# A change to a kernel

A Trainium2 kernel in raw Bass. Each change is traced through the code before it is run; then its result is given, and at the end why.

## The inputs

From the reference program:

~~~python
D_MODEL = 2048
BATCH = 1
SEQ = 512
DEPTH = 2
CHUNK = 64
Q_BLOCK = 128
HEAD_DIM = 128
N_H = (D_MODEL // 2) // HEAD_DIM
BRANCH_WIDTH = N_H * HEAD_DIM
A_LEFT_CHUNKS = 8
A_BAND = (A_LEFT_CHUNKS + 1) * CHUNK
REL_CLIP = 128
D_QK_DIM = HEAD_DIM // 2
D_V_DIM = HEAD_DIM
ROPE_THETA = 500000.0
ROPE_DIM = D_QK_DIM // 4
EPS = 1e-6
N_EVEN = (DEPTH + 1) // 2
N_ODD = DEPTH // 2
EVEN_SIZES = [BRANCH_WIDTH] * 8
ODD_SIZES = [BRANCH_WIDTH] * 4 + [N_H] + [N_H * D_QK_DIM] * 4 + [BRANCH_WIDTH] * 2
EVEN_IN = sum(EVEN_SIZES)
ODD_IN = sum(ODD_SIZES)
kernel_name = "hybrid_chunk_streaming_encoder"
_drawn_inputs = setup_inputs
def setup_inputs(seed: int = 0) -> dict:
    key = jax.random.key(seed)
    ks = jax.random.split(key, 20)
    f32 = jnp.float32
    x = jax.random.normal(ks[0], (BATCH, SEQ, D_MODEL), f32)
    offset = jax.random.randint(ks[1], (BATCH, 1), 0, 64) * CHUNK
    positions = (offset + jnp.arange(SEQ, dtype=jnp.int32)[None, :]).astype(jnp.int32)
    return {
        "x": x,
        "positions": positions,
        "even_w_in": jax.random.normal(ks[2], (N_EVEN, D_MODEL, EVEN_IN), f32) * D_MODEL ** -0.5,
        "even_rel_bias": jax.random.normal(ks[3], (N_EVEN, N_H, 2 * REL_CLIP + 1), f32) * 0.5,
        "even_w_out": jax.random.normal(ks[4], (N_EVEN, 2 * BRANCH_WIDTH, D_MODEL), f32) * (2 * BRANCH_WIDTH) ** -0.5,
        "even_norm_pre": 1.0 + 0.05 * jax.random.normal(ks[5], (N_EVEN, D_MODEL), f32),
        "even_norm_post": 1.0 + 0.05 * jax.random.normal(ks[6], (N_EVEN, D_MODEL), f32),
        "odd_w_in": jax.random.normal(ks[7], (N_ODD, D_MODEL, ODD_IN), f32) * D_MODEL ** -0.5,
        "odd_forget_bias": jax.random.uniform(ks[8], (N_ODD, N_H), f32, 1.0, 5.0),
        "odd_lambda_q1": 0.1 * jax.random.normal(ks[9], (N_ODD, D_QK_DIM), f32),
        "odd_lambda_k1": 0.1 * jax.random.normal(ks[10], (N_ODD, D_QK_DIM), f32),
        "odd_lambda_q2": 0.1 * jax.random.normal(ks[11], (N_ODD, D_QK_DIM), f32),
        "odd_lambda_k2": 0.1 * jax.random.normal(ks[12], (N_ODD, D_QK_DIM), f32),
        "odd_subln": 1.0 + 0.05 * jax.random.normal(ks[13], (N_ODD, D_V_DIM), f32),
        "odd_w_out": jax.random.normal(ks[14], (N_ODD, 2 * BRANCH_WIDTH, D_MODEL), f32) * (2 * BRANCH_WIDTH) ** -0.5,
        "odd_norm_pre": 1.0 + 0.05 * jax.random.normal(ks[15], (N_ODD, D_MODEL), f32),
        "odd_norm_post": 1.0 + 0.05 * jax.random.normal(ks[16], (N_ODD, D_MODEL), f32),
    }
def setup_inputs(seed=0):
    import zlib
    import numpy as np
    out = dict(_drawn_inputs(seed))
    spreads = {}
    factors = {'odd_lambda_q1': 25.637,
     'odd_lambda_k1': 44.706,
     'odd_lambda_q2': 8.0,
     'odd_lambda_k2': 8.0}
    for name, (base, spread) in spreads.items():
        noise = np.random.default_rng([zlib.crc32(name.encode()), seed]).standard_normal(out[name].shape)
        drawn = base * np.exp(spread * noise) if base else spread * noise
        out[name] = __import__('jax').numpy.asarray(drawn.astype(out[name].dtype))
    for name, factor in factors.items():
        out[name] = (out[name] * factor).astype(out[name].dtype)
    return out
~~~

## The kernel

This version passes the check below. Parts that the changes do not touch are left out, as marked.

~~~python
import math
from collections import namedtuple
from contextlib import ExitStack
import concourse.bass as bass
import numpy as np
from concourse import mybir
F32 = mybir.dt.float32
F32R = mybir.dt.float32r
I32 = mybir.dt.int32
ALU = mybir.AluOpType
ACT = mybir.ActivationFunctionType
P = 128
SEQ = 512
D = 2048
HEADS = 8
CHUNK = 64
KT = D // P
TT = SEQ // P
WIDTH = HEADS * P
CLIP = 128
EPS = 1e-6
ROUND = 1.5 * 2.0 ** 23
PI_DOWN = float(np.nextafter(np.float32(math.pi), np.float32(0)))
ROPE_STEPS = 13
LAMBDA_INIT = 0.8 - 0.6 * math.exp(-0.3)
ROPE_DIM, ROPE_THETA, DQK = 16, 500000.0, 64
MASKED = -1e30
SLOTS = 16
UNIT_KT = 4
W_RING = 8
RAW_RING = 4
AHEAD = 6
LAYER_UNITS = (2 * HEADS + 4) * SLOTS
ALL_UNITS = 2 * LAYER_UNITS
OFF = [0, 128, 384, 768]
SCORES = 1280
T_START = {"A": 5, "B": 7, "C": 5, "D": 7}
C_COL, C_ID, C_MEAN, C_MC = 0, 4, 132, 260
C_STAGED = C_MC + P
C_MA, C_MB, C_ALL = C_STAGED, C_STAGED + SEQ, C_STAGED + 2 * SEQ
SQ_SCALE = 2.0 ** -8
SQ_CLIP = 2e19
MS_LIMIT = float(np.float32(2.0 ** 128 * SQ_SCALE ** 2 / P))
H_PARTS = ((1,) * TT, (1,) * (TT - 1) + (4,))
D_COLS = 4 * WIDTH + HEADS
def two_pi_parts():
    parts, rest = [], 2 * math.pi
    for _ in range(3):
        scale = 2.0 ** (7 - math.floor(math.log2(rest)))
        parts.append(math.floor(rest * scale) / scale)
        rest -= parts[-1]
    return parts + [rest]
TWO_PI = two_pi_parts()
Head = namedtuple("Head", "layer i second")
def heads_split(n):
    return {0: (1, 2, 3), SLOTS - 1: (SLOTS - 1,)}.get(n, (n + 3,) if n + 3 < SLOTS - 1 else ())
def is_first(h, layer=0):
    return isinstance(h.i, int) and h == (layer, 0, 0)
def first_turn(kd, out_now):
    return T_START[kd] - (1 if out_now and kd == "D" else 0)
def kind(h):
    return "ABCD"[2 * h.layer + h.second]
# ... lines 63 to 80 left out
def build(nc, x, positions, even_w_in, even_rel_bias, even_w_out, even_norm_pre, even_norm_post,
          odd_w_in, odd_forget_bias, lq1, lk1, lq2, lk2, odd_subln, odd_w_out, odd_norm_pre, odd_norm_post,
          consts, out):
    ctx = ExitStack()
    with ctx:
        def sb(name, shape, dt=F32):
            return ctx.enter_context(nc.sbuf_tensor(name, shape, dt))
        def sem(name):
            return ctx.enter_context(nc.semaphore(name))
        class Tally:
            def __init__(self, name, A, B, C, D):
                self.sem, self.n = sem(name), (A, B, C, D)
            def at(self, h, n=0):
                a, b = self.n[2 * h.layer:2 * h.layer + 2]
                base = HEADS * (self.n[0] + self.n[1]) if h.layer else 0
                if a == b:
                    return (2 * h.i + h.second) * a + (base + n)
                return h.i * (a + b) + (base + (a if h.second else 0) + n)
        def wait(eng, s, value):
            if not (isinstance(value, int) and value <= 0):
                eng.wait_ge(s, value)
        UH = sb("UH", [P, KT, SEQ], F32R)
        UL = sb("UL", [P, KT, SEQ], F32R)
        Y = sb("Y", [P, KT * SEQ])
        heads_out = Y[:, :].rearrange("p (k s) -> p k s", k=KT)
        stream = Y[:, :].rearrange("p (t d) -> p t d", t=TT)
        WH = sb("WH", [P, W_RING, SEQ], F32R)
        WL = sb("WL", [P, W_RING, SEQ], F32R)
        RAW = sb("RAW", [P, RAW_RING, 2 * SEQ])
        scratch = sb("scratch", [P, 7168])
        Pa, Pb, Pc = (scratch[:, n * SCORES:(n + 1) * SCORES] for n in range(3))
        vT, gT, gate, rot, rot2 = (scratch[:, 3 * SCORES + n * SEQ:3 * SCORES + (n + 1) * SEQ] for n in range(5))
        sq, rnorm = Pc[:, 0:SEQ], Pc[:, SEQ:2 * SEQ]
        gpre = scratch[:, 0:D]
        hbuf = [scratch[:, D * (n + 1):D * (n + 2)] for n in range(2)]
        gpost = [scratch[:, 3 * D + n * SEQ:3 * D + (n + 1) * SEQ] for n in range(2)]
        ring_end = RAW[:, 2:4, :].rearrange("p s n -> p (s n)")
        residual = [[hbuf[0], hbuf[1], ring_end, hbuf[0]], hbuf + [scratch[:, 0:D], ring_end]]
        u_tile = [[stream[:, 0, :], stream[:, 1, :], hbuf[0], hbuf[1]],
                  [hbuf[1], ring_end, hbuf[1], hbuf[0]]]
        ang, turns, other = (hbuf[0][:, n * SEQ:(n + 1) * SEQ] for n in range(3))
        qH, qL, kH, kL = (sb(n, [P, SEQ], F32R) for n in ("qH", "qL", "kH", "kL"))
        vH, vL = (sb(n, [P, SEQ], F32R) for n in ("vH", "vL"))
        PTH, PTL = (sb(n, [P, 2, SEQ], F32R) for n in ("PTH", "PTL"))
        CR = sb("CR", [P, C_STAGED], F32R)
        mask_a, mask_b = sb("mask_a", [P, SEQ]), sb("mask_b", [P, SEQ])
        ident = sb("ident", [P, P])
        ccol = sb("ccol", [P, 4])
        COS, SIN = sb("COS", [P, SEQ]), sb("SIN", [P, SEQ])
        addend = sb("addend", [P, SEQ])
        bias_rows = scratch[0:HEADS, 3 * D:3 * D + 3 * P]
        bias_in = scratch[0:HEADS, 3 * D + 3 * P:3 * D + 3 * P + 2 * CLIP + 1]
        z_both, z, z_low, soft, cum_rows = (scratch[0:n * HEADS, c * SEQ:(c + 1) * SEQ]
                                            for n, c in ((2, 0), (1, 0), (1, 1), (1, 2), (1, 3)))
        staged = ring_end[:, 0:C_STAGED]
        subln = sb("subln", [P, 1])
        fbias = sb("fbias", [HEADS, 1])
        lam_in = sb("lam_in", [P, 4, DQK])
        lam = sb("lam", [P, 4])
        wf_raw = sb("wf_raw", [P, KT, HEADS])
        wf = sb("wf", [P, KT, 2 * HEADS], F32R)
        wfH, wfL = wf[:, :, 0:HEADS], wf[:, :, HEADS:2 * HEADS]
        mx, nmx, rsum, rinv = (sb(n, [P, 2, TT]) for n in ("mx", "nmx", "rsum", "rinv"))
        warm = sb("warm", [P, 3])
        ss = sb("ss", [P, TT, 4])
        ssum, sroot, rstd = (sb(n, [P, 4, TT]) for n in ("ssum", "sroot", "rstd"))
        banks = ctx.enter_context(nc.psum_tensor("banks", [P, 8, SEQ], F32))
        bank = [banks[:, n, :] for n in range(8)]
        S_tile = [bank[4][:, 256:384], bank[4][:, 0:256], bank[3][:, 0:384], bank[2][:, :]]
        BANK_TILES = [(0, 1), (2,), (3,)]
        OUT = bank[7]
        bias_scratch = nc.dram_tensor("bias_scratch", [HEADS, 3 * P], F32, kind="Internal").ap()
        bias_tiles = nc.dram_tensor("bias_tiles", [HEADS, P, 2 * P], F32, kind="Internal").ap()
        cum_dram = nc.dram_tensor("cum_dram", [HEADS, SEQ], F32, kind="Internal").ap()
        h_mid = nc.dram_tensor("h_mid", [SEQ, D], F32, kind="Internal").ap()
        raw_in = [sem(f"raw_in{n}") for n in range(RAW_RING)]
        past_wait_sp = sem("past_wait_sp")
        w_hi, w_lo, w_used = sem("w_hi"), sem("w_lo"), sem("w_used")
        x_in = [sem(f"x_in{t}") for t in range(TT)]
        bias_loaded, bias_masked = Tally("bias_loaded", 16, 0, 0, 0), Tally("bias_masked", 1, 0, 0, 0)
# ... lines 161 to 167 left out
        vt_out, v_turned = Tally("vt_out", 1, 1, 1, 1), Tally("v_turned", 1, 1, 1, 1)
        g_out, gate_step = Tally("g_out", 2, 2, 2, 2), Tally("gate_step", 3, 3, 3, 3)
        qk_done, sc_out = Tally("qk_done", 3, 3, 3, 6), Tally("sc_out", 3, 3, 3, 6)
        negmax, exped = Tally("negmax", 4, 0, 4, 8), Tally("exped", 4, 1, 4, 8)
        sp_act, sp_dve = Tally("softplus_act", 0, 3, 0, 0), Tally("softplus_dve", 0, 6, 0, 0)
        inv = Tally("inv", 1, 0, 1, 2)
        p_half = Tally("p_half", 0, 0, 0, 4)
        p_ready = Tally("p_ready", 4, 0, 4, 4)
        p_turned, pt_hi, pt_split = (Tally(n, 4, 4, 4, 4) for n in ("p_turned", "pt_hi", "pt_split"))
        pv_done, y_ready = Tally("pv_done", 4, 4, 4, 4), Tally("y_ready", 1, 1, 1, 1)
        sq_act, sq_lo, ms_done = Tally("sq_act", 0, 0, 0, 2), Tally("sq_lo", 0, 0, 0, 1), Tally("ms_done", 0, 0, 0, 1)
        rn_act, sg = Tally("rn_act", 0, 0, 0, 1), Tally("scaled_gate", 0, 0, 0, 3)
        clipped = Tally("clipped", 0, 0, 0, 1)
        z_moved, cum_saved, cum_loaded = sem("z_moved"), sem("cum_saved"), Tally("cum_loaded", 0, 0, 16, 0)
        y_hi, y_lo = sem("y_hi"), sem("y_lo")
        o_done, o_out = sem("o_done"), sem("o_out")
        h_in = [sem(f"h_in{t}") for t in range(TT)]
        gpre_in, gpost_in = sem("gpre_in"), [sem("gpost_in0"), sem("gpost_in1")]
        o_taken = sem("o_taken")
        norm_v, norm_a = sem("norm_v"), sem("norm_a")
        u_turned, u_hi, u_lo = (sem(n) for n in ("u_turned", "u_hi", "u_lo"))
        u_scaled, h_new, gained = ([sem(f"{n}{t}") for t in range(TT)] for n in ("u_scaled", "h_new", "gained"))
        out_saved, warmed = sem("out_saved"), sem("warmed")
        h_saved = [sem(f"h_saved{t}") for t in range(TT)]
        bias_v, bias_saved, bias_tiled = sem("bias_v"), sem("bias_saved"), sem("bias_tiled")
        rope_v, rope_a = sem("rope_v"), sem("rope_a")
        lam_v, lam_a = sem("lam_v"), sem("lam_a")
        addend_zeroed, copied = sem("addend_zeroed"), sem("copied")
        bias_row_in, past_wait_pool = sem("bias_row_in"), sem("past_wait_pool")
        past_wait_dve = sem("past_wait_dve")
        maxed0 = Tally("maxed0", 1, 0, 1, 2)
        w_in = [w[0].rearrange("(k p) n -> p k n", p=P) for w in (even_w_in, odd_w_in)]
        w_out = [w[0].rearrange("(k p) n -> p k n", p=P) for w in (even_w_out, odd_w_out)]
        def steps(*names):
            return {step: n + 1 for n, step in enumerate(names)}
        a_count = steps(*[(step, 0, t) for t in range(TT) for step in ("square", "root")],
                        ("root", 1, 0), ("root", 1, 1), ("square", 2, 0), ("root", 2, 0), ("root", 1, 2),
                        ("square", 2, 1), ("root", 2, 1), ("square", 2, 2), ("root", 2, 2), ("root", 1, 3),
                        ("square", 2, 3), ("root", 2, 3), *[("root", 3, t) for t in range(TT)])
        v_count = steps(*[("inverse", 0, t) for t in range(TT)],
                        ("sum", 1, 0), ("inverse", 1, 0), ("sum", 1, 1), ("inverse", 1, 1), ("inverse", 2, 0),
                        ("sum", 1, 2), ("inverse", 1, 2), ("inverse", 2, 1),
                        ("sum", 1, 3), ("inverse", 1, 3), ("inverse", 2, 2), ("inverse", 2, 3),
                        *[(step, 3, t) for t in range(TT) for step in ("sum", "inverse")])
        wf_hi, wf_lo, f_done, f_v, f_a = (sem(n) for n in ("wf_hi", "wf_lo", "f_done", "f_v", "f_a"))
        POOL_TILES = (2, 3)
        def turn_bank(stage, t, c):
            return bank[c + (4 * (t % 2) if stage == 0 else 0)]
        def unit0(h):
            return (2 * h.i + h.second) * SLOTS + h.layer * LAYER_UNITS
        def unit0_out(layer, j):
            return SLOTS * j + (layer * LAYER_UNITS + 2 * HEADS * SLOTS)
        def windows(eng, layer, window, out_window):
            window(Head(layer, 0, 0), None)
            window(Head(layer, 0, 1), Head(layer, 0, 0))
            with eng.Fori(1, HEADS) as i:
                window(Head(layer, i, 0), Head(layer, i - 1, 1))
                window(Head(layer, i, 1), Head(layer, i, 0))
            out_window(layer, 0, Head(layer, HEADS - 1, 1))
            for j in range(1, TT):
                out_window(layer, j, None)
        block = ctx.enter_context(nc.Block())
        @block.sync
        def _(sp):
            first = C_ID + P
            sp.dma_start(staged[:, 0:first], consts[:, 0:first]).then_inc(c_in, 16)
            sp.dma_start(stream[:, 0, :], x[0, 0:P, :]).then_inc(x_in[0], 16)
            sp.dma_start(gpre, even_norm_pre[0:1, :].to_broadcast([P, D])).then_inc(gpre_in, 16)
            for t in range(1, TT):
                sp.dma_start(stream[:, t, :], x[0, t * P:(t + 1) * P, :]).then_inc(x_in[t], 16)
            sp.dma_start(staged[:, first:C_STAGED], consts[:, first:C_STAGED]).then_inc(c_rest_in, 16)
            def load(slot, value, parts):
                if isinstance(value, int):
                    wait(sp, w_lo, value)
                else:
                    value = sp.to_reg(value)
                    sp.wait_ge(w_lo, value)
                    sp.sem_inc(past_wait_sp, 1)
                for dst, src in parts:
                    sp.dma_start(dst, src).then_inc(raw_in[slot], 16)
            def load_gain(layer, j):
                g = (even_norm_post, odd_norm_post)[layer]
                sp.dma_start(gpost[j % 2], g[0:1, j * SEQ:(j + 1) * SEQ].to_broadcast([P, SEQ])
                             ).then_inc(gpost_in[j % 2], 16)
            def load_residual(layer, t):
                src = (x[0], h_mid)[layer]
                sp.dma_start(residual[layer][t], src[t * P:(t + 1) * P, :]).then_inc(h_in[t], 16)
            def save_h(t):
                sp.wait_ge(h_new[t], 1)
                sp.dma_start(h_mid[t * P:(t + 1) * P, :], stream[:, t, :]).then_inc(h_saved[t], 16)
            def between_layers():
                sp.wait_ge(w_lo, unit0(Head(1, 0, 0)))
                load_residual(0, 2)
                sp.wait_ge(h_new[0], 1)
                load_residual(0, 3)
                for t in range(3):
                    save_h(t)
                sp.wait_ge(u_turned, 4 * (TT + 2))
            def load_block(h, c, cols):
                for half in range(2):
                    m = 2 * c + half
                    if m == 2 and is_first(h, 1):
                        between_layers()
                    if m == 4 and is_first(h, 1):
                        save_h(3)
                    if m == 2 and is_first(h):
                        sp.wait_ge(c_copied, 1)
                    dst = RAW[:, m % RAW_RING, :].rearrange("p (k n) -> p k n", k=2 * UNIT_KT)
                    k0, at, parts = half * 2 * UNIT_KT, 0, []
                    for col, n in cols:
                        parts.append((dst[:, :, at:at + n], w_in[h.layer][:, k0:k0 + 2 * UNIT_KT, bass.ds(col, n)]))
                        at += n
                    load(m % RAW_RING, unit0(h) + (2 * m + 2 - 2 * RAW_RING), parts)
            def load_pair(layer, i):
                for second in range(2):
                    h = Head(layer, i, second)
                    for c in range(4):
                        if kind(h) != "D":
                            cols = [(i * P + (4 * second + c) * WIDTH, P)]
                        elif c < 2:
                            cols = [(i * DQK + (D_COLS + (2 * c + n) * HEADS * DQK), DQK) for n in range(2)]
                        else:
                            cols = [(i * P + (D_COLS + 4 * HEADS * DQK + (c - 2) * WIDTH), P)]
                        load_block(h, c, cols)
            def load_out(layer, j):
                for m in range(SLOTS // 2):
                    if j == 1 and m == 5:
                        last = Head(layer, HEADS - 1, 1)
                        sp.wait_ge(y_ready.sem, y_ready.at(last, 1))
                        load_gain(layer, 0)
                        load_gain(layer, 1)
                        if layer:
                            for t in range(3):
                                sp.wait_ge(h_saved[t], 16)
                                load_residual(1, t)
                        else:
                            load_residual(0, 0)
                            load_residual(0, 1)
                            sp.dma_start(gpre, odd_norm_pre[0:1, :].to_broadcast([P, D])).then_inc(gpre_in, 16)
                    if j >= 2 and m == 2:
                        sp.wait_ge(o_taken, TT * (layer * TT + j - 1))
                        load_gain(layer, j)
                    load(m % RAW_RING, unit0_out(layer, j) + (2 * m + 2 - 2 * RAW_RING),
                         [(RAW[:, m % RAW_RING, :].rearrange("p (k n) -> p k n", k=2),
                           w_out[layer][:, 2 * m:2 * m + 2, j * SEQ:(j + 1) * SEQ])])
            for layer in range(2):
                load_pair(layer, 0)
                with sp.Fori(1, HEADS) as i:
                    load_pair(layer, i)
                for j in range(TT):
                    load_out(layer, j)
            sp.wait_ge(w_lo, 2 * LAYER_UNITS)
            sp.wait_ge(h_saved[3], 16)
            load_residual(1, 3)
            for t in range(TT):
                n = D // H_PARTS[1][t]
                for part in range(H_PARTS[1][t]):
                    sp.wait_ge(h_new[t], 1 + part + 1)
                    cols = slice(part * n, (part + 1) * n)
                    sp.dma_start(out[0, t * P:(t + 1) * P, cols], stream[:, t, cols]).then_inc(out_saved, 16)
            sp.wait_ge(out_saved, 16 * sum(H_PARTS[1]))
        @block.gpsimd
        def _(pool):
            def times_gain(layer, t):
                if layer:
                    pool.wait_ge(h_new[t], 1)
                else:
                    pool.wait_ge(x_in[t], 16)
                pool.wait_ge(gpre_in, 16 * (layer + 1))
                if layer and t == 2:
                    pool.wait_ge(u_turned, 4 * (TT + 1))
                nc.gpsimd.tensor_tensor(u_tile[layer][t], stream[:, t, :], gpre, ALU.mult).then_inc(gained[t], 1)
            for t in POOL_TILES:
                times_gain(0, t)
            pool.dma_start(mask_a[:, :], consts[:, C_MA:C_MA + SEQ]).then_inc(masks_in, 16)
            pool.dma_start(mask_b[:, :], consts[:, C_MB:C_MB + SEQ]).then_inc(masks_in, 16)
            pool.dma_start(bias_in[:, :], even_rel_bias[0]).then_inc(bias_row_in, 16)
            pool.wait_ge(bias_v, 2)
            pool.dma_start(bias_scratch, bias_rows[:, :]).then_inc(bias_saved, 16)
            pool.wait_ge(bias_saved, 16)
            toeplitz = bass.AP(tensor=bias_scratch.tensor, offset=bias_scratch.offset + P - 1,
                               ap=[[3 * P, HEADS], [-1, P], [1, 2 * P]])
            pool.dma_start(bias_tiles, toeplitz).then_inc(bias_tiled, 16)
            for n, vector in enumerate((lq1, lk1, lq2, lk2)):
                pool.dma_start(lam_in[:, n, :], vector[0:1, :].to_broadcast([P, DQK])).then_inc(small_in, 16)
            pool.dma_start(COS[:, :].bitcast(I32), positions[0:1, :].to_broadcast([P, SEQ])).then_inc(small_in, 16)
            with nc.allow_non_contiguous_dma(reason="small, once"):
                pool.dma_start(fbias[:, :], odd_forget_bias[0, :].rearrange("(p a) -> p a", a=1)).then_inc(small_in, 16)
                pool.dma_start(subln[:, :], odd_subln[0, :].rearrange("(p a) -> p a", a=1)).then_inc(small_in, 16)
                pool.dma_start(wf_raw[:, :, :], w_in[1][:, :, 4 * WIDTH:4 * WIDTH + HEADS]).then_inc(small_in, 16)
            pool.wait_ge(bias_tiled, 16)
            pool.wait_ge(addend_zeroed, 1)
            def load_bias(i):
                if isinstance(i, int):
                    wait(pool, negmax.sem, negmax.at(Head(0, i, 0)))
                else:
                    value = pool.to_reg(negmax.at(Head(0, i, 0)))
                    pool.wait_ge(negmax.sem, value)
                    pool.sem_inc(past_wait_pool, 1)
                pool.dma_start(addend[:, 2 * P:4 * P], bias_tiles[bass.ds(i, 1), :, :].rearrange("a p n -> (a p) n")
                               ).then_inc(bias_loaded.sem, 16)
            load_bias(0)
            with pool.Fori(1, HEADS) as i:
                load_bias(i)
            for t in POOL_TILES:
                times_gain(1, t)
            pool.wait_ge(f_v, 1)
# ... lines 375 to 378 left out
            def load_cum(i):
                value = negmax.at(Head(1, i, 0))
                if isinstance(i, int):
                    pool.wait_ge(negmax.sem, value)
                else:
                    value = pool.to_reg(value)
                    pool.wait_ge(negmax.sem, value)
                    pool.sem_inc(past_wait_pool, 1)
                pool.dma_start(addend[:, :], cum_dram[bass.ds(i, 1), :].to_broadcast([P, SEQ])
                               ).then_inc(cum_loaded.sem, 16)
# ... lines 389 to 394 left out
        def _(pe):
            def product(acc, lhs, rhs, start, stop):
                for n, (a, b) in enumerate(((0, 0), (0, 1), (1, 0))):
                    last = nc.tensor.matmul(acc, lhs[a], rhs[b], start=start and n == 0, stop=stop and n == 2)
                return last
            def turn(stage, t):
                pe.wait_ge(u_scaled[t], stage + 1)
                before = (t - 1 if stage else t - 2)
                for c in range(4):
                    if before >= 0:
                        pe.wait_ge(u_lo, 4 * (stage * TT + before) + c + 1)
                    for k in range(4):
                        kt = 4 * c + k
                        last = nc.tensor.transpose(turn_bank(stage, t, c)[:, k * P:(k + 1) * P],
                                                   u_tile[stage][t][:, kt * P:(kt + 1) * P], ident[:, :])
                    last.then_inc(u_turned, 1)
            def forget(half):
                if half == 0:
                    pe.wait_ge(o_out, TT * TT)
                pe.wait_ge(u_lo, 4 * (TT + 2 * half + 2))
                cols = slice(half * 2 * P, (half + 1) * 2 * P)
                for kt in range(KT):
                    nc.tensor.matmul(bank[7][0:2 * HEADS, cols], wf[:, kt, :], UH[:, kt, cols], start=kt == 0,
                                     stop=False)
                    last = nc.tensor.matmul(bank[7][0:HEADS, cols], wfH[:, kt, :], UL[:, kt, cols], start=False,
                                            stop=kt == KT - 1)
                if half:
                    last.then_inc(f_done, 1)
            def unit(h, n):
                c, part = divmod(n, 4)
                acc = bank[c % 2]
                if part == 0:
                    rotated = kind(h) == "D"
                    for s, v in (((vt_out, vt_out.at(h)),), ((g_out, g_out.at(h)),),
                                 ((rot_raw, rot_raw.at(h, 1)) if rotated else (q_split, q_split.at(h, 1)),),
                                 ((rot_raw, rot_raw.at(h, 2)) if rotated else (k_split, k_split.at(h, 1)),))[c]:
                        wait(pe, s.sem, v)
                pe.wait_ge(w_lo, unit0(h) + (n + 1))
                for j in range(UNIT_KT):
                    kt, slot, cols = part * UNIT_KT + j, n % W_RING, slice(j * P, (j + 1) * P)
# ... lines 435 to 469 left out
            def times_v(h, kt):
                if kt == 0:
                    wait(pe, y_ready.sem, y_ready.at(h))
                pe.wait_ge(pt_split.sem, pt_split.at(h, kt + 1))
                cols, n = slice(kt * P, (kt + 1) * P), SEQ - kt * P
                product(OUT[:, kt * P:SEQ], (vH[:, cols], vL[:, cols]),
                        (PTH[:, kt % 2, 0:n], PTL[:, kt % 2, 0:n]), kt == 0, kt == TT - 1).then_inc(pv_done.sem, 1)
# ... lines 477 to 492 left out
            def prepare(h, n, att):
                if n == 14:
                    pe.wait_ge(vt_out.sem, vt_out.at(h, 1))
                    if att:
                        pe.wait_ge(pt_split.sem, pt_split.at(att, 4))
                    for t in range(TT):
                        last = nc.tensor.transpose(bank[6][:, t * P:(t + 1) * P], vT[:, t * P:(t + 1) * P], ident[:, :])
                    last.then_inc(v_turned.sem, 1)
            def window(h, att):
                for n in range(SLOTS):
                    if att:
                        attend(att, n)
                    prepare(h, n, att)
                    unit(h, n)
            def out_window(layer, j, att):
                for n in range(SLOTS):
# ... lines 509 to 511 left out
                    if j == TT - 1 and n >= SLOTS // 2:
                        continue
                    pe.wait_ge(w_lo, unit0_out(layer, j) + (n + 1))
                    for t in range(TT):
                        if n == 0 and att:
                            pe.wait_ge((vt_out, g_out, sc_out, sc_out)[t].sem,
                                       (vt_out, g_out, sc_out, sc_out)[t].at(Head(layer, HEADS, 0)))
                        elif n == 0 and j >= 2:
                            pe.wait_ge(o_out, TT * (layer * TT + j - 2) + t + 1)
# ... lines 521 to 528 left out
                for t in range(TT):
                    cols = slice(t * P, (t + 1) * P)
                    for n in range(SLOTS // 2, SLOTS):
                        if t == 0:
                            pe.wait_ge(w_lo, unit0_out(layer, j) + (n + 1))
                        last = product(bank[4 * (j % 2) + t], (UH[:, n, cols], UL[:, n, cols]),
                                       (WH[:, n % W_RING, :], WL[:, n % W_RING, :]), False, n == SLOTS - 1)
# ... lines 536 to 551 left out
        def _(act):
            def run(done, out_, in_, func, **kw):
                nc.scalar.activation(out_, in_, func, **kw).then_inc(done, 1)
            def split_unit(u, n, ring_value):
                slot, m = n % W_RING, (n % SLOTS) // 2
                act.wait_ge(raw_in[m % RAW_RING], ring_value)
                wait(act, w_used, u + (1 - W_RING))
                half = n % 2
                run(w_hi, WH[:, slot, :], RAW[:, m % RAW_RING, half * SEQ:(half + 1) * SEQ], ACT.Copy)
            def loaded(h, m):
                before = 2 * 16 * 2 * HEADS + 2 * 16 * TT
                own = 16 * (m // RAW_RING + 1)
                if h.layer == 0:
                    return (2 * h.i + h.second) * 32 + own
                if h.second:
                    return h.i * 80 + (before + 32 + own + 16)
                return h.i * 80 + (before + own)
            def loaded_out(layer, j, m):
                before = (2 * 16 * 2 * HEADS + 2 * 16 * TT + 80 * HEADS) if layer else 2 * 16 * 2 * HEADS
                return j * 32 + (before + 16 * (m // RAW_RING + 1))
            def split(n, here, after):
                ahead = n + AHEAD
                place, which = (here, ahead) if ahead < SLOTS else (after, ahead - SLOTS)
                if place is None:
                    return
                if isinstance(place, Head):
                    split_unit(unit0(place) + which, which, loaded(place, which // 2))
                else:
                    layer, j = place
                    split_unit(unit0_out(layer, j) + which, which, loaded_out(layer, j, which // 2))
            def following(h):
                if not h.second:
                    return Head(h.layer, h.i, 1)
                if isinstance(h.i, int) and h.i == HEADS - 1:
                    return (h.layer, 0)
                return Head(h.layer, h.i + 1, 0)
            def pre_norm(layer, t):
                norm = 2 * layer
                run(norm_a, UL[:, :, t * P:(t + 1) * P], stream[:, t, :].rearrange("p (k n) -> p k n", k=KT), ACT.Square,
                    accum_out=ssum[:, norm, t:t + 1])
                act.wait_ge(norm_a, a_count["square", norm, t])
                run(norm_a, sroot[:, norm, t:t + 1], ssum[:, norm, t:t + 1], ACT.Sqrt, scale=1.0 / D, bias=ccol[:, 2:3])
            def post_norm(layer, t):
                norm = 2 * layer + 1
                act.wait_ge(norm_v, v_count["sum", norm, t])
                run(norm_a, sroot[:, norm, t:t + 1], ssum[:, norm, t:t + 1], ACT.Sqrt, scale=1.0 / D, bias=ccol[:, 2:3])
            def turned_hi(stage, t):
                for c in range(4):
                    act.wait_ge(u_turned, 4 * (stage * TT + t) + c + 1)
                    run(u_hi, UH[:, 4 * c:4 * c + 4, t * P:(t + 1) * P],
                        turn_bank(stage, t, c).rearrange("p (k n) -> p k n", k=4), ACT.Copy)
            def attend(h, n, out_now=False):
                kd = kind(h)
                if n == 0:
                    act.wait_ge(w_used, unit0(h) + SLOTS)
                    wait(act, y_ready.sem, y_ready.at(h))
                    run(g_out.sem, gT, bank[1][:, :], ACT.Copy)
# ... lines 609 to 641 left out
            def prepare(h, n):
                rotated = kind(h) == "D"
                for c, (hi, high) in enumerate(((q_hi, qH), (k_hi, kH))):
                    scale = (1.0 if c else DQK ** -0.5 if rotated else P ** -0.5)
                    if n == 4 * c + 4:
                        act.wait_ge(w_used, unit0(h) + 4 * (c + 1))
                        if rotated:
                            if c:
# ... lines 650 to 660 left out
                if n == 12:
                    act.wait_ge(w_used, unit0(h) + 12)
                    wait(act, v_turned.sem, v_turned.at(h))
                    run(vt_out.sem, vT, bank[0][:, :], ACT.Copy)
# ... lines 665 to 677 left out
                        run(f_a, soft, soft, ACT.Exp, scale=-1.0)
                        act.wait_ge(f_a, 2)
                        run(f_a, soft, soft, ACT.Ln, bias=1.0)
                    if is_first(h) and n == 12:
                        for k, table in enumerate((COS, SIN)):
                            act.wait_ge(rope_v, ROPE_STEPS)
                            run(rope_a, table[:, :], (turns, ang)[k], ACT.Sin)
                    if is_first(h) and n == 14:
                        act.wait_ge(lam_v, 3)
                        run(lam_a, lam[:, 0:2], lam[:, 0:2], ACT.Exp)
                        act.wait_ge(small_in, 16 * 8)
                        run(wf_hi, wfH, wf_raw[:, :, :], ACT.Copy)
                    split(n, h, following(h))
            def result(layer, j, t):
                act.wait_ge(o_taken, TT * (layer * TT + j) + t + 1)
                run(o_out, bank[4 * (j % 2) + t], bank[4 * (j % 2) + t], ACT.Square, accum_out=ss[:, t, j:j + 1])
            def split_head(layer, kt):
                h = Head(layer, kt % HEADS, kt // HEADS)
                act.wait_ge(y_ready.sem, y_ready.at(h, 1))
                run(y_hi, UH[:, kt, :], heads_out[:, kt, :], ACT.Copy)
            def out_window(layer, j, att):
                for n in range(SLOTS):
                    if att:
                        if n == 0:
                            act.wait_ge(w_used, unit0_out(layer, 0))
                            split_head(layer, 0)
                        attend(att, n, True)
                        for kt in heads_split(n):
                            split_head(layer, kt)
                    elif 2 <= n < 2 + TT:
                        result(layer, j - 1, n - 2)
                    if j == TT - 1 and n == 8:
                        run(warmed, warm[:, layer:layer + 1], ccol[:, 2:3], ACT.Sqrt)
                    if j < TT - 1 or n + AHEAD < SLOTS:
                        split(n, (layer, j), (layer, j + 1))
                    elif n % 2 == 0:
                        result(layer, j, n // 2 - 5)
                    else:
                        t = n // 2 - 5
                        post_norm(layer, t)
                        if t and layer == 0:
                            pre(t - 1)
            def pre(t):
                act.wait_ge(h_new[t], 1)
                pre_norm(1, t)
            act.wait_ge(copied, 2)
            run(warmed, warm[:, 2:3], ccol[:, 2:3], ACT.Sqrt)
            act.wait_ge(x_in[0], 16)
            pre_norm(0, 0)
            for t in range(1, TT):
                act.wait_ge(x_in[t], 16)
                pre_norm(0, t)
                turned_hi(0, t - 1)
            act.wait_ge(c_in, 16)
            act.wait_ge(c_rest_in, 16)
            run(c_copied, CR[:, :], staged, ACT.Copy)
            turned_hi(0, TT - 1)
            for n in range(AHEAD):
                split_unit(n, n, loaded(Head(0, 0, 0), n // 2))
            windows(act, 0, window, out_window)
            pre(2)
            result(0, 3, 3)
            turned_hi(1, 0)
            post_norm(0, 3)
            turned_hi(1, 1)
            for n in range(2):
                split_unit(LAYER_UNITS + n, n, loaded(Head(1, 0, 0), n // 2))
            pre(3)
            turned_hi(1, 2)
            turned_hi(1, 3)
            for n in range(2, AHEAD):
                split_unit(LAYER_UNITS + n, n, loaded(Head(1, 0, 0), n // 2))
            windows(act, 1, window, out_window)
            result(1, 3, 3)
            post_norm(1, 3)
        @block.vector
        def _(dve):
            def past_wait():
                dve.sem_inc(past_wait_dve, 1)
            def sub(done, out_, a, b):
                nc.vector.tensor_tensor(out_, a, b, ALU.subtract).then_inc(done, 1)
            def split_unit(u, n):
                slot, m, half = n % W_RING, (n % SLOTS) // 2, n % 2
                dve.wait_ge(w_hi, u + 1)
                sub(w_lo, WL[:, slot, :], RAW[:, m % RAW_RING, half * SEQ:(half + 1) * SEQ], WH[:, slot, :].bitcast(F32))
            def split(n, here, after):
                ahead = n + AHEAD
                place, which = (here, ahead) if ahead < SLOTS else (after, ahead - SLOTS)
                if place is None:
                    return
                u = unit0(place) if isinstance(place, Head) else unit0_out(*place)
                split_unit(u + which, which)
            def following(h):
                if not h.second:
                    return Head(h.layer, h.i, 1)
                if isinstance(h.i, int) and h.i == HEADS - 1:
                    return (h.layer, 0)
                return Head(h.layer, h.i + 1, 0)
            def invert_root(norm, t):
                dve.wait_ge(norm_a, a_count["root", norm, t])
                nc.vector.reciprocal(rstd[:, norm, t:t + 1], sroot[:, norm, t:t + 1]).then_inc(norm_v, 1)
                dve.wait_ge(norm_v, v_count["inverse", norm, t])
            def pre_norm(layer, t):
                invert_root(2 * layer, t)
                dve.wait_ge(gpre_in, 16 * (layer + 1))
                if t in POOL_TILES:
                    dve.wait_ge(gained[t], layer + 1)
                    nc.vector.tensor_scalar(u_tile[layer][t], u_tile[layer][t], rstd[:, 2 * layer, t:t + 1], None,
                                            ALU.mult).then_inc(u_scaled[t], 1)
                    return
                nc.vector.scalar_tensor_tensor(out=u_tile[layer][t], in0=stream[:, t, :],
                                               scalar=rstd[:, 2 * layer, t:t + 1], in1=gpre,
                                               op0=ALU.mult, op1=ALU.mult).then_inc(u_scaled[t], 1)
            def turned_lo(stage, t):
                for c in range(4):
                    dve.wait_ge(u_hi, 4 * (stage * TT + t) + c + 1)
                    part = (slice(None), slice(4 * c, 4 * c + 4), slice(t * P, (t + 1) * P))
                    sub(u_lo, UL[part], turn_bank(stage, t, c).rearrange("p (k n) -> p k n", k=4),
                        UH[part].bitcast(F32))
            def rotate(h, c):
                def step(k, ins):
                    ins.then_inc(rot_step.sem, 1)
                    if k < 4:
                        dve.wait_ge(rot_step.sem, rot_step.at(h, 4 * c + k))
# ... lines 802 to 949 left out
                    dve.wait_ge(v_hi.sem, v_hi.at(h, 1))
                    sub(v_split.sem, vL[:, :], bank[6][:, :], vH[:, :].bitcast(F32))
            def window(h, att):
                for n in range(SLOTS):
                    if att:
                        attend(att, n)
                    prepare(h, n, att)
                    if is_first(h):
                        once(n)
                    if is_first(h, 1):
                        forget(n)
                    split(n, h, following(h))
            def split_head(layer, kt):
                dve.wait_ge(y_hi, layer * KT + kt + 1)
                sub(y_lo, UL[:, kt, :], heads_out[:, kt, :], UH[:, kt, :].bitcast(F32))
            def result(layer, j, t):
                if t < TT - 1:
                    dve.wait_ge(o_done, (TT - 1) * (layer * TT + j) + t + 1)
                else:
                    dve.wait_ge(w_used, unit0_out(layer, j) + SLOTS)
                dve.wait_ge(gpost_in[j % 2], 16 * (2 * layer + j // 2 + 1))
                nc.vector.tensor_tensor(stream[:, t, j * SEQ:(j + 1) * SEQ], bank[4 * (j % 2) + t], gpost[j % 2],
                                        ALU.mult).then_inc(o_taken, 1)
            def out_window(layer, j, att):
                for n in range(SLOTS):
                    if att:
                        if n == 0:
                            split_head(layer, 0)
                        attend(att, n, True)
                        for kt in heads_split(n):
                            split_head(layer, kt)
                    elif 2 <= n < 2 + TT:
                        result(layer, j - 1, n - 2)
                    if j < TT - 1 or n + AHEAD < SLOTS:
                        split(n, (layer, j), (layer, j + 1))
                    elif n % 2 == 0:
                        result(layer, j, n // 2 - 5)
                    else:
                        t = n // 2 - 5
                        sum_squares(layer, t)
                        invert_root(2 * layer + 1, t)
                        post_norm(layer, t)
                        if t and layer == 0:
                            pre_norm(1, t - 1)
            def sum_squares(layer, t):
                norm = 2 * layer + 1
                dve.wait_ge(o_out, TT * (layer * TT + 3) + t + 1)
                nc.vector.tensor_reduce(ssum[:, norm, t:t + 1], ss[:, t, :], mybir.AxisListType.X,
                                        ALU.add).then_inc(norm_v, 1)
            def post_norm(layer, t):
                dve.wait_ge(h_in[t], 16 * (layer + 1))
                n = D // H_PARTS[layer][t]
                for c in range(0, D, n):
                    nc.vector.scalar_tensor_tensor(out=stream[:, t, c:c + n], in0=stream[:, t, c:c + n],
                                                   scalar=rstd[:, 2 * layer + 1, t:t + 1],
                                                   in1=residual[layer][t][:, c:c + n],
                                                   op0=ALU.mult, op1=ALU.add).then_inc(h_new[t], 1)
            def forget(n):
                if n == 1:
                    dve.wait_ge(f_done, 1)
                    nc.vector.tensor_copy(z_both, bank[7][0:2 * HEADS, :]).then_inc(f_v, 1)
                if n == 5:
                    dve.wait_ge(z_moved, 16)
                    nc.vector.scalar_tensor_tensor(out=z, in0=z, scalar=fbias[:, 0:1], in1=z_low, op0=ALU.add,
                                                   op1=ALU.add).then_inc(f_v, 1)
                if n == 7:
                    dve.wait_ge(f_a, 3)
                    nc.vector.tensor_scalar(z, z, 0.0, None, ALU.min).then_inc(f_v, 1)
                    dve.wait_ge(f_v, 3)
                    nc.vector.tensor_tensor_scan(cum_rows, z, soft, 0.0, ALU.add, ALU.subtract).then_inc(f_v, 1)
                if n == 8:
                    for t in range(TT):
                        dve.wait_ge(h_saved[t], 16)
            rope_n = [0]
            def rope(ins):
                rope_n[0] += 1
                ins.then_inc(rope_v, 1)
                dve.wait_ge(rope_v, rope_n[0])
            def once(n):
                if n == 2:
# ... lines 1030 to 1074 left out
            nc.vector.memset(addend[:, :], 0.0).then_inc(addend_zeroed, 1)
            pre_norm(0, 0)
            pre_norm(0, 1)
            turned_lo(0, 0)
            for t in range(2, TT):
                pre_norm(0, t)
                turned_lo(0, t - 1)
            turned_lo(0, TT - 1)
# ... lines 1083 to 1088 left out
            invert_root(1, 3)
            post_norm(0, 3)
            pre_norm(1, 2)
            turned_lo(1, 1)
            for n in range(2):
                split_unit(LAYER_UNITS + n, n)
            pre_norm(1, 3)
            turned_lo(1, 2)
            turned_lo(1, 3)
# ... lines 1098 to 1102 left out
            invert_root(3, 3)
            post_norm(1, 3)
_INS = ["x", "positions", "even_w_in", "even_rel_bias", "even_w_out", "even_norm_pre", "even_norm_post",
        "odd_w_in", "odd_forget_bias", "odd_lambda_q1", "odd_lambda_k1", "odd_lambda_q2", "odd_lambda_k2",
        "odd_subln", "odd_w_out", "odd_norm_pre", "odd_norm_post"]
def kernel(**inputs):
    import concourse.bacc as _bacc
    from concourse.bass_utils import run_bass_kernel_spmd as _run
    nc = _bacc.Bacc("TRN2", target_bir_lowering=False, num_devices=1)
    arrays = {f"in_{name}": np.ascontiguousarray(inputs[name]) for name in _INS}
    arrays["in_constants"] = constants()
    args = [nc.dram_tensor(name, a.shape, mybir.dt.from_np(a.dtype), kind="ExternalInput").ap()
            for name, a in arrays.items()]
    out = nc.dram_tensor("out_hidden", (1, SEQ, D), F32, kind="ExternalOutput").ap()
    build(nc, *args, out)
    r = _run(nc, [arrays], core_ids=[0])
    return r.results[0]["out_hidden"]
~~~

## The check

Each version is built for the chip and then run in the instruction-level simulator with its race detector on. The run must end, and the outputs must be finite and agree with the reference within bounds. A version can fail by a data race, a semaphore race, a deadlock, NaN or inf, wrong values, a read of memory that it has not written, or a refusal by the build. The simulator fills memory that was never written with NaN and refuses most reads of bytes that still belong to an earlier tile.

## Change 1, to the kernel above

~~~diff
--- before.py
+++ after.py
@@ -201,12 +201,12 @@
         def steps(*names):
             return {step: n + 1 for n, step in enumerate(names)}
         a_count = steps(*[(step, 0, t) for t in range(TT) for step in ("square", "root")],
-                        ("root", 1, 0), ("root", 1, 1), ("square", 2, 0), ("root", 2, 0), ("root", 1, 2),
-                        ("square", 2, 1), ("root", 2, 1), ("square", 2, 2), ("root", 2, 2), ("root", 1, 3),
+                        ("root", 1, 0), ("root", 1, 1), ("square", 2, 0), ("root", 2, 0),
+                        ("square", 2, 1), ("root", 2, 1), ("root", 1, 2), ("square", 2, 2), ("root", 2, 2), ("root", 1, 3),
                         ("square", 2, 3), ("root", 2, 3), *[("root", 3, t) for t in range(TT)])
         v_count = steps(*[("inverse", 0, t) for t in range(TT)],
                         ("sum", 1, 0), ("inverse", 1, 0), ("sum", 1, 1), ("inverse", 1, 1), ("inverse", 2, 0),
-                        ("sum", 1, 2), ("inverse", 1, 2), ("inverse", 2, 1),
+                        ("inverse", 2, 1), ("sum", 1, 2), ("inverse", 1, 2),
                         ("sum", 1, 3), ("inverse", 1, 3), ("inverse", 2, 2), ("inverse", 2, 3),
                         *[(step, 3, t) for t in range(TT) for step in ("sum", "inverse")])
         wf_hi, wf_lo, f_done, f_v, f_a = (sem(n) for n in ("wf_hi", "wf_lo", "f_done", "f_v", "f_a"))
@@ -711,12 +711,13 @@
                     if j < TT - 1 or n + AHEAD < SLOTS:
                         split(n, (layer, j), (layer, j + 1))
                     elif n % 2 == 0:
+                        if layer == 0 and n == 14:
+                            pre(1)
                         result(layer, j, n // 2 - 5)
                     else:
-                        t = n // 2 - 5
-                        post_norm(layer, t)
-                        if t and layer == 0:
-                            pre(t - 1)
+                        post_norm(layer, n // 2 - 5)
+                        if layer == 0 and n == 13:
+                            pre(0)
             def pre(t):
                 act.wait_ge(h_new[t], 1)
                 pre_norm(1, t)
@@ -983,14 +984,16 @@
                     if j < TT - 1 or n + AHEAD < SLOTS:
                         split(n, (layer, j), (layer, j + 1))
                     elif n % 2 == 0:
+                        if layer == 0 and n == 14:
+                            pre_norm(1, 1)
                         result(layer, j, n // 2 - 5)
                     else:
                         t = n // 2 - 5
                         sum_squares(layer, t)
                         invert_root(2 * layer + 1, t)
                         post_norm(layer, t)
-                        if t and layer == 0:
-                            pre_norm(1, t - 1)
+                        if layer == 0 and n == 13:
+                            pre_norm(1, 0)
             def sum_squares(layer, t):
                 norm = 2 * layer + 1
                 dve.wait_ge(o_out, TT * (layer * TT + 3) + t + 1)
~~~

### Trace

1. The hunks, in order.
 - Hunk 1a, `a_count`: ("square",2,1) and ("root",2,1) move ahead of ("root",1,2). Values on `norm_a`.
 - Hunk 1b, `v_count`: ("inverse",2,1) moves ahead of ("sum",1,2). Values on `norm_v`.
 - Hunk 2, ScalarE `out_window`: `pre(0)` stays at n=13. `pre(1)` moves from after `post_norm(0,2)` at n=15 to before `result(0,3,2)` at n=14. It touches `stream[:,1,:]`, `UL[:,:,128:256]`, `ssum`, `sroot`, `norm_a`, `h_new[1]`.
 - Hunk 3, VectorE `out_window`: `pre_norm(1,0)` stays at n=13. `pre_norm(1,1)` moves from after `post_norm(0,2)` at n=15 to before `result(0,3,2)` at n=14. It touches `rstd`, `gpre`, `stream[:,1,:]`, `u_tile[1][1]`, `u_scaled[1]`, `norm_a`, `norm_v`.

2. Hunk 1a against the new ScalarE program. Stage 0 gives counts 1 to 8. For layer 0, j=3, ScalarE issues: n=10 `result` t=0; n=11 root(1,0), 9; n=12 `result` t=1; n=13 root(1,1), 10, then `pre(0)`, square 11 and root 12; n=14 `pre(1)`, square 13 and root 14, then `result` t=2; n=15 root(1,2), 15. After the window `pre(2)` gives 16 and 17, and `post_norm(0,3)` gives 18. The new list is root10=9, root11=10, sq20=11, root20=12, sq21=13, root21=14, root12=15, sq22=16, root22=17, root13=18. The counts agree.

3. Hunk 1b against the new VectorE program. Stage 0 gives 1 to 4. n=11: sum10=5, inv10=6. n=13: sum11=7, inv11=8, and `pre_norm(1,0)` gives inv20=9. n=14: inv21=10. n=15: sum12=11, inv12=12. The list reads inv20, inv21, sum12, inv12, which is the same order. The lines between the window and `invert_root(1, 3)` are left out, but counts from 13 on are unchanged by the diff.

4. Does ScalarE's `pre(1)` at n=14 deadlock? It waits `h_new[1]` >= 1, which VectorE supplies in `post_norm(0,1)` at n=13. VectorE at n=14 then waits `norm_a` >= 14, which `pre(1)` supplies. ScalarE's next item, `result(0,3,2)`, waits `o_taken` >= 15, which VectorE supplies after its `pre_norm`. The chain runs one way, without a cycle.

5. ScalarE's square dumps into `UL[:, :, 128:256]`. Might TensorE still be reading these columns for the output product? In j=3 TensorE does n=8..15 for each t in turn, with `(UH[:, n, cols], UL[:, n, cols])`. `h_new[1]` >= 1 stands behind `post_norm(0,1)`, which stands behind `o_out` for t=1, behind `o_taken`, behind `o_done` >= 9+2 = 11 in VectorE's `result`. That is past tile 1's products, so its columns are free. The wait `act.wait_ge(h_new[t], 1)` moved along with the write.

6. VectorE's `pre_norm(1,1)`: the operands. t=1 is not in `POOL_TILES`, so it runs `scalar_tensor_tensor(out=u_tile[layer][t], in0=stream[:, t, :], scalar=rstd[:, 2, 1:2], in1=gpre)`. `stream[:,1,:]` was written by `post_norm(0,1)` at n=13; ScalarE's root, awaited through `norm_a` >= 14, comes after `h_new[1]`, so that read is ordered. `gpre` is covered by `gpre_in` >= 32. `rstd` is covered by the wait on `norm_v` >= 10.

7. The destination. `u_tile[1] = [hbuf[1], ring_end, hbuf[1], hbuf[0]]`, so `u_tile[1][1]` is `ring_end`, that is `RAW[:, 2:4, :]`. Who else owns `ring_end` here? `residual[0] = [hbuf[0], hbuf[1], ring_end, hbuf[0]]`, so `residual[0][2]` is the same bytes: the residual rows of tile 2, read by `post_norm(0,2)`.

8. When is that residual loaded? SyncE's `between_layers` does `sp.wait_ge(w_lo, unit0(Head(1, 0, 0)))` and then `load_residual(0, 2)`. LAYER_UNITS = (16+4)*16 = 320. VectorE raises `w_lo` to 320 with its last split of layer 0, at j=3, n=9 (9+6 = 15). So the DMA into `ring_end` may be issued from just after VectorE's n=9, and it signals only `h_in[2]`.

9. When is it read? `post_norm(0,2)` at n=15 does `dve.wait_ge(h_in[t], 16 * (layer + 1))` with t=2, then reads `in1=residual[layer][t]`. Before the change the order on VectorE was: wait `h_in[2]`, read `ring_end`, then `pre_norm(1,1)` overwrites `ring_end`. Now `pre_norm(1,1)` writes `ring_end` at n=14, ahead of both the wait and the read.

10. Does anything else order the n=14 write after the DMA? VectorE's waits between n=9 and n=14 are `o_done`, `gpost_in`, `o_out`, `norm_a`, `norm_v`, `gpre_in`, `h_in[0]` and `h_in[1]`. `h_in[0]` and `h_in[1]` belong to the loads issued in `load_out(0, 1)` at m=5, before the tile 2 load, into `hbuf[0]` and `hbuf[1]`. `gpre_in` was also issued there. Neither ScalarE nor TensorE waits `h_in[2]` in the printed lines that feed these counts. SyncE after the issue waits only `h_new[0]`, which does not wait for its own DMA. The Trainium skill's DMA page states that only the full increment of a DMA's completion semaphore tells that the data has landed. So nothing orders the DMA's write of `ring_end` against VectorE's write of `ring_end`.

11. Could the reverse order hold instead, the DMA being issued after the write? It waits only `w_lo` >= 320, reached at n=9, so that is not ordered either. Two unordered writers meet in the same 16 KiB per partition.

12. The values too. If the DMA lands first, as is likely, VectorE's n=14 write destroys the tile 2 residual, and `post_norm(0,2)` adds u of tile 1 in place of x of tile 2: finite and wrong. If the DMA lands later, u of tile 1 is lost before TensorE's `turn(1,1)`. That transpose waits only `u_scaled[1]` >= 2, which rises at n=14, so its reads of `ring_end` are also unordered with the DMA. Neither order gives a right result.

13. The remaining moves. `hbuf[1]`, the destination of `pre_norm(1,0)`, is still written after `post_norm(0,1)` reads it at n=13. Layer 1 takes neither new branch, since both test `layer == 0`. `u_scaled[1]` still rises once per layer.

14. Weighing. The counters and waits are consistent, so neither deadlock nor a semaphore race is expected. The fault is that `ring_end` is taken as `u_tile[1][1]` while it is the landing place of `residual[0][2]`, ahead of the only wait on `h_in[2]`. The unordered DMA write against the VectorE write exists on every schedule and is met before the wrong value could be compared at the end. The forecast is a data race, with wrong values behind it.

Verdict before the run: it fails with a data race (chance of passing: 3 in 100).

### Result

The version failed with a data race.

~~~text
RaceCondition: Single-core race (core 0)
WRITE(RAW) without proper synchronization with prior op WRITE(RAW) that updates h_in2 to 16, but this WRITE only waited on h_in2 >= 0. The prior op is SDMA packets on HWDGE queue of SP (qSPDynamicHW) engines 0,1,2,3,4,5,6,7,8,9,10,11,12,13,14,15 (#176 on engine 0).
Prior Instruction I-322 :  SP DMACopy wait:S[w_lo]>=320 out=[dt.float32@RAW_set+2048:[[4096, 128], [1, 2048]]] in=[dt.float32@in_x_set+524288:[[2048, 128], [1, 2048]]] queue=qSPDynamicHW mode=Copy oob_is_err=True cce_op=AluOpType.bypass single_packet=False ant_dge_precooked=True  update:S[h_in2]+=16
Current Instruction I-7636 : DVE TensorScalarPtr wait:S[gpre_in]>=32 out=[dt.float32@RAW_set+2048:[[4096, 128], [1, 2048]]] in=[dt.float32@Y_set+2048:[[8192, 128], [1, 2048]], dt.float32@rstd_set+9:[[16, 128], [1, 1]], dt.float32@scratch_set:[[7168, 128], [1, 2048]]] op0=AluOpType.mult reverse0=False op1=AluOpType.mult reverse1=False apply_transpose=False is_tensor_scalar_addr=False is_scalar_tensor_tensor=True is_tensor_tensor_scan=False negate_second_output=False  update:S[u_scaled1]++1
~~~

## Trying a fix

Step 10 found it: I-322 is the `load_residual(0, 2)` issued at `w_lo` >= 320, I-7636 is `pre_norm(1, 1)`, with `h_in2` unawaited. Merely waiting would destroy the residual (step 12), so tile 2 needs another landing place: `hbuf[0]`, with tile 3 loaded there after `h_new[2]`.

~~~diff
--- before.py
+++ after.py
@@ -116,5 +116,5 @@
         gpost = [scratch[:, 3 * D + n * SEQ:3 * D + (n + 1) * SEQ] for n in range(2)]
         ring_end = RAW[:, 2:4, :].rearrange("p s n -> p (s n)")
-        residual = [[hbuf[0], hbuf[1], ring_end, hbuf[0]], hbuf + [scratch[:, 0:D], ring_end]]
+        residual = [[hbuf[0], hbuf[1], hbuf[0], hbuf[0]], hbuf + [scratch[:, 0:D], ring_end]]
         u_tile = [[stream[:, 0, :], stream[:, 1, :], hbuf[0], hbuf[1]],
                   [hbuf[1], ring_end, hbuf[1], hbuf[0]]]
@@ -258,9 +258,9 @@
             def between_layers():
                 sp.wait_ge(w_lo, unit0(Head(1, 0, 0)))
+                sp.wait_ge(h_new[0], 1)
                 load_residual(0, 2)
-                sp.wait_ge(h_new[0], 1)
-                load_residual(0, 3)
                 for t in range(3):
                     save_h(t)
+                load_residual(0, 3)
                 sp.wait_ge(u_turned, 4 * (TT + 2))
             def load_block(h, c, cols):
~~~

`ring_end` then holds only u of tile 1, written after the last layer 0 splits and reloaded after `u_turned` >= 24. `hbuf[0]` passes from residual 0 to 2 to 3 behind `h_new[0]` and the `h_new[2]` wait inside `save_h(2)`. Neither load waits on its own reader, so no cycle appears, and counts stand. Some VectorE and TensorE lines after the window are not printed; a second fault there is the small remaining risk. Chance of passing: 90 in 100.

The patched version passed the check.

The patched version passed the check, though it was not run on a chip. This bears out that separate bytes for tile 2's residual and tile 1's u close the race. The patch cures the fault and keeps the early `pre_norm(1, 1)`. It adds order: tile 2's load now waits `h_new[0]`, and tile 3's waits `h_new[1]` and `h_new[2]` besides `h_new[0]`. The two edits were not tested apart.

## Why change 1 failed

The deciding rule is in the message and the Trainium skill's DMA page: only the full completion count shows that the data has landed. In the passing kernel `post_norm(0, 2)` stood before `pre_norm(1, 1)` on VectorE, so the wait and the read of the residual preceded the overwrite. On a chip the result would be wrong: whichever write lands last, a residual or a normalised tile is lost.

The trace in hindsight. The trace's forecast was right. Steps 7 to 9 and the conclusion of step 10 decided it, and the message names the same two writes.

Step 10: "SyncE after the issue waits only `h_new[0]`". It also waits `h_new[1]` and `h_new[2]` in `save_h`, then `u_turned` >= 24; none of these waits puts the DMA's landing before the VectorE write.

Step 11: "the same 16 KiB per partition". `ring_end` holds 2·1024 floats, 8 KiB.

Step 12: "waits only `u_scaled[1]` >= 2", "its reads of `ring_end` are also unordered with the DMA". `turn(1, 1)` also waits `u_lo` >= 17 to 20. Those follow ScalarE's `turned_hi(1, 0)`, issued after `pre(2)`, which waits `h_new[2]`, hence `h_in[2]` >= 16. The reads are ordered; the lost data remains. The failing run stopped at the race, so the predicted wrong values were not seen; the patched version passed.

To carry over. When a write moves earlier on one engine's queue, list every alias of its destination, and check that each write and read of those bytes that must come first, a DMA's landing included, is still ordered before it.
